# Transformer layer with convolution, dilated attention and top-4 mixture of experts

A Trainium2 kernel in Tile, and a series of changes to it. Each change is traced through the code, then its result is given.

A front phase streams weights through five-slot `wpool`, computes the gated convolution on VectorE while TensorE runs projections and attention, then applies the output projection, a layer norm and the router. The router ranks experts by load, and `plan()` packs the 32-row blocks of each rank into groups of four. For each group `slots` finds token indices and gathers rows from `x1d` by indirect DMA, `xpose` transposes them, `expert` runs the gate, up and down matmuls, and `combine` adds the result into `acc`. Rows beyond a rank's capacity are handled by a dynamic loop, after which a second layer norm writes the output. Dependencies between tiles are tracked and turned into semaphores, and each tile waits at its first write for a slot of its tag.

## The inputs

The reference program's inputs, by name, type and shape:

~~~text
x: float32 [1, 512, 1024]
positions: int32 [1, 512]
w_in: float32 [1, 1024, 2560]
conv_w: float32 [1, 31, 512]
conv_b: float32 [1, 512]
conv_ln_g: float32 [1, 512]
conv_ln_b: float32 [1, 512]
conv_pw_w: float32 [1, 512, 512]
conv_pw_b: float32 [1, 512]
w_out: float32 [1, 1024, 1024]
ln1_g: float32 [1, 1024]
ln1_b: float32 [1, 1024]
router_w: float32 [1, 1024, 32]
router_b: float32 [1, 32]
exp_w_gate: float32 [1, 32, 1024, 1024]
exp_b_gate: float32 [1, 32, 1024]
exp_w_up: float32 [1, 32, 1024, 1024]
exp_b_up: float32 [1, 32, 1024]
exp_w_down: float32 [1, 32, 1024, 1024]
exp_b_down: float32 [1, 32, 1024]
ln2_g: float32 [1, 1024]
ln2_b: float32 [1, 1024]
~~~

## The kernel

This version passes the check below.

~~~python
import math
from contextlib import ExitStack
import concourse.bass as bass
import concourse.tile as tile
from concourse import mybir
from concourse.bass import ds
from concourse._compat import with_exitstack
F32 = mybir.dt.float32
F32R = mybir.dt.float32r
BF = mybir.dt.bfloat16
I32 = mybir.dt.int32
U32 = mybir.dt.uint32
AF = mybir.ActivationFunctionType
OP = mybir.AluOpType
AX = mybir.AxisListType
T, D, H, E, NE, TOPK = 512, 1024, 8, 64, 32, 4
TT, KT = T // 128, D // 128
DC = 512
KW = 31
EPS = 1e-5
ALPHA = float(2.0 ** 0.25)
LIMIT, SALPHA = 7.0, 1.702
BIG = 65536.0
NBLK = [4] + [4] * 7 + [3] * 8 + [2] * 14 + [1] * 2
def plan():
    by = {n: [p for p in range(1, NE) if NBLK[p] == n] for n in (4, 3, 2, 1)}
    seq = [0]
    for _ in range(7):
        seq += [by[4].pop(0), by[2].pop(0)]
    for _ in range(4):
        seq += [by[3].pop(0), by[3].pop(0), by[2].pop(0)]
    seq += by[2] + by[1]
    rows, n = [], 0
    for p in seq:
        rows.append((p, [((n + b) // 4, (n + b) % 4) for b in range(NBLK[p])]))
        n += NBLK[p]
    return rows, -(-n // 4)
C_ID, C_MASK, C_INVF, C_TRI, C_IOTA1, C_IOTA32 = 0, 128, 640, 672, 800, 1312
C_QOFF, C_P1, C_EID, C_KEYC, C_KEYR, C_HI, C_CAP, CN = 1344, 1345, 1346, 1347, 1348, 1380, 1384, 1416
def shape_constants():
    import numpy as np
    c = np.zeros((128, CN), np.float32)
    p = np.arange(128)
    c[:, C_ID:C_ID + 128] = np.eye(128)
    dlt = p[:, None] + 384 - np.arange(512)[None, :]
    mult = ((dlt <= 128) * 1 + (dlt % 4 == 0) * 1 + (dlt % 16 == 0) * 1) * (dlt >= 0)
    c[:, C_MASK:C_MASK + 512] = np.where(mult > 0, np.log(np.maximum(mult, 1)), -1e30)
    c[:, C_INVF:C_INVF + 32] = 10000.0 ** (-np.arange(0, 64, 2, dtype=np.float64) / 64)
    c[:, C_TRI:C_TRI + 128] = p[:, None] < p[None, :]
    c[:, C_IOTA1:C_IOTA1 + 512] = np.arange(1, 513)
    c[:, C_IOTA32:C_IOTA32 + 32] = np.arange(32)
    c[:, C_QOFF] = p // 32 - 4
    c[:, C_P1] = p + 1
    c[:, C_EID] = p % 32
    c[:, C_KEYC] = 31 - p % 32 + BIG * (p % 32 == 0)
    c[:, C_KEYR:C_KEYR + 32] = 31 - np.arange(32) + BIG * (np.arange(32) == 0)
    c[:, C_HI:C_HI + 4] = 128 * np.arange(4)
    c[:, C_CAP:C_CAP + 32] = 32 * np.array(NBLK)
    return c
@with_exitstack
def tile_layer(ctx: ExitStack, tc: tile.TileContext, x, positions, w_in, conv_w, conv_b, conv_ln_g,
               conv_ln_b, conv_pw_w, conv_pw_b, w_out, ln1_g, ln1_b, router_w, router_b, exp_w_gate,
               exp_b_gate, exp_w_up, exp_b_up, exp_w_down, exp_b_down, ln2_g, ln2_b, cst_d, out,
               stop=None, dbg=None):
    nc = tc.nc
    V, S, P, G, SP = nc.vector, nc.scalar, nc.tensor, nc.gpsimd, nc.sync
    PSUM = bass.MemoryType.PSUM
    NW, NWB = 5, 2
    per = ctx.enter_context(tc.tile_pool(name="per", bufs=1))
    wpool = ctx.enter_context(tc.tile_pool(name="wts", bufs=NW))
    dram = ctx.enter_context(tc.tile_pool(name="scr", bufs=1, space=bass.MemoryType.DRAM))
    ctx.enter_context(tc.manual_schedule())
    stream, got = [], {}
    def win(name, c0):
        def f():
            t = wpool.tile([128, KT, 512], F32, name="wt")
            SP.dma_start(t, w_in[0, :, c0:c0 + 512].rearrange("(k p) f -> p k f", p=128))
            got[name] = t
        return f
    def wpw():
        t = wpool.tile([128, 4, 512], F32, name="wt")
        SP.dma_start(t, conv_pw_w[0].rearrange("(k p) f -> p k f", p=128))
        got["pw"] = t
    def wout(i):
        def f():
            t = wpool.tile([128, 4, 1024], F32, name="wt")
            SP.dma_start(t, w_out[0, i * 512:(i + 1) * 512, :].rearrange("(k p) f -> p k f", p=128))
            got["wo", i] = t
        return f
    stream += [("a", f) for f in (win("gt", 512), win("a", 0), win("q", 1024), win("k", 1536),
                                  win("v", 2048), wpw, wout(0), wout(1))]
    nxt = [0]
    made, freed = {"a": 0, "b": 0}, {"a": 0, "b": 0}
    size = {"a": NW, "b": NWB}
    def advance(ring=None):
        if ring:
            freed[ring] += 1
        while nxt[0] < len(stream):
            r, f = stream[nxt[0]]
            if made[r] - freed[r] >= size[r]:
                break
            f()
            made[r] += 1
            nxt[0] += 1
    cst = per.tile([128, CN], F32, name="cst")
    S.dma_start(cst, cst_d)
    acc = per.tile([128, TT, D], F32, name="acc")
    for tt in range(TT):
        SP.dma_start(acc[:, tt], x[0, tt * 128:(tt + 1) * 128, :])
    advance()
    def bc(ap, n):
        return bass.AP(tensor=ap.tensor, offset=ap.offset, ap=[[0, 128], [1, n]])
    ident = cst[:, C_ID:C_ID + 128]
    identb = per.tile([128, 128], BF, name="identb")
    V.tensor_copy(identb, ident)
    tri = per.tile([128, 128], BF, name="tri")
    V.tensor_copy(tri, cst[:, C_TRI:C_TRI + 128])
    onesb = per.tile([128, 128], BF, name="onesb")
    V.memset(onesb, 1.0)
    x1d = dram.tile([T * 4, 256], F32, name="x1d")
    fr = ExitStack()
    fp = fr.enter_context(tc.tile_pool(name="front", bufs=1))
    fw = fr.enter_context(tc.tile_pool(name="fwork", bufs=2))
    pg = fr.enter_context(tc.tile_pool(name="pg", bufs=3, space=PSUM))
    pS = fr.enter_context(tc.tile_pool(name="pS", bufs=2, space=PSUM))
    pT = fr.enter_context(tc.tile_pool(name="pT", bufs=2, space=PSUM))
    pO = fr.enter_context(tc.tile_pool(name="pO", bufs=1, space=PSUM))
    cw = fp.tile([36, DC], F32, name="cw")
    S.dma_start(cw[0:KW], conv_w[0])
    for i, v in enumerate((conv_b, conv_ln_g, conv_ln_b, conv_pw_b)):
        S.dma_start(cw[KW + i:KW + i + 1], v)
    posi = fp.tile([128, TT], I32, name="posi")
    S.dma_start(posi, positions[0].rearrange("(t p) -> p t", p=128))
    rw = fp.tile([128, 8, NE], F32, name="rw")
    rsrc = router_w[0].rearrange("(h l q c) e -> l q c h e", h=2, l=4, q=4, c=32)
    for l in range(4):
        for q in range(4):
            S.dma_start(rw[l * 32:(l + 1) * 32, 2 * q:2 * q + 2, :], rsrc[l, q])
    rb = fp.tile([128, NE], F32, name="rb")
    S.dma_start(rb, bc(router_b, NE))
    posf = fp.tile([128, TT], F32, name="posf")
    V.tensor_copy(posf, posi)
    rt = fw.tile([128, 4, TT, 32], F32, name="t1", bufs=1)
    ang, kk, sn, cs = (rt[:, i] for i in range(4))
    V.tensor_tensor(ang, cst[:, None, C_INVF:C_INVF + 32].to_broadcast([128, TT, 32]),
                    posf[:, :, None].to_broadcast([128, TT, 32]), OP.mult)
    MAGIC = 12582912.0
    V.tensor_scalar(kk, ang, 1.0 / (2 * math.pi), MAGIC, op0=OP.mult, op1=OP.add)
    V.tensor_scalar(kk, kk, MAGIC, None, op0=OP.subtract)
    for cpart in (6.28125, 0.0019350051879882812, 3.0199159819540e-07):
        V.scalar_tensor_tensor(ang, kk, -cpart, ang, op0=OP.mult, op1=OP.add)
    PI_DN = 3.1415925
    V.tensor_scalar(ang, ang, PI_DN, -PI_DN, op0=OP.min, op1=OP.max)
    V.scalar_tensor_tensor(kk, ang, -1.0, ang, op0=OP.mult, op1=OP.max)
    hpi = fp.tile([128, 1], F32, name="hpi")
    V.memset(hpi, math.pi / 2)
    S.activation(sn, ang, AF.Sin)
    S.activation(cs, kk, AF.Sin, bias=hpi, scale=-1.0)
    rot = {}
    for nm, sc in (("q", 0.125), ("k", 1.0)):
        co = fp.tile([128, TT, E], F32, name="co" + nm)
        si = fp.tile([128, TT, E], F32, name="si" + nm)
        for hf in range(2):
            V.tensor_scalar(co[:, :, hf * 32:(hf + 1) * 32], cs, sc, None, op0=OP.mult)
            V.tensor_scalar(si[:, :, hf * 32:(hf + 1) * 32], sn, sc if hf else -sc, None, op0=OP.mult)
        rot[nm] = (co, si)
    cT = fp.tile([128, 4, 36], F32, name="cT")
    ps = pT.tile([128, 512], F32, name="pt")
    for c in range(4):
        P.transpose(ps[:, c * 36:c * 36 + 35], cw[0:35, c * 128:(c + 1) * 128], ident[0:35, 0:35])
    S.activation(cT[:, :, 0:35], ps[:, 0:144].rearrange("p (c k) -> p c k", c=4)[:, :, 0:35], AF.Copy)
    xT = fp.tile([128, KT, T], F32, name="xT")
    for tt in range(TT):
        for hf in range(2):
            ps = pg.tile([128, 4, 128], F32, name="pgt")
            for j in range(4):
                k = hf * 4 + j
                P.transpose(ps[:, j], acc[:, tt, k * 128:(k + 1) * 128], ident)
            dst = xT[:, hf * 4:hf * 4 + 4, tt * 128:(tt + 1) * 128]
            if hf:
                S.activation(dst, ps, AF.Copy)
            else:
                V.tensor_copy(dst, ps)
    PADW = KW - 1
    u = fp.tile([128, 4, PADW + T], F32, name="u")
    V.memset(u[:, :, 0:PADW], 0.0)
    cv = fp.tile([128, 4, T], F32, name="cv")
    convq = []
    def conv_op(c, j):
        if j == 0:
            V.tensor_scalar(cv[:, c], u[:, c, 0:T], cT[:, c, 0:1], cT[:, c, KW:KW + 1], op0=OP.mult,
                            op1=OP.add)
        else:
            V.scalar_tensor_tensor(cv[:, c], u[:, c, j:j + T], cT[:, c, j:j + 1], cv[:, c], op0=OP.mult,
                                   op1=OP.add)
    def conv(n):
        for _ in range(min(n, len(convq))):
            conv_op(*convq.pop(0))
    for c in range(4):
        pgt = pg.tile([128, T], F32, name="pgt")
        for k in range(KT):
            P.matmul(pgt, got["gt"][:, k, c * 128:(c + 1) * 128], xT[:, k], start=(k == 0), stop=(k == KT - 1))
        sg = fw.tile([128, T], F32, name="sg")
        S.activation(sg, pgt, AF.Sigmoid)
        pa = pg.tile([128, T], F32, name="pgt")
        for k in range(KT):
            P.matmul(pa, got["a"][:, k, c * 128:(c + 1) * 128], xT[:, k], start=(k == 0), stop=(k == KT - 1))
        V.tensor_tensor(u[:, c, PADW:PADW + T], pa, sg, OP.mult)
        convq += [(c, j) for j in range(KW)]
        conv(22)
    advance("a")
    advance("a")
    qT = fp.tile([128, 4, T], F32, name="qT")
    kTt = fp.tile([128, 4, T], F32, name="kTt")
    vt = fp.tile([128, TT, DC], F32, name="vt")
    def proj(tt):
        tok = slice(tt * 128, (tt + 1) * 128)
        for nm, dst in (("q", qT), ("k", kTt), ("v", None)):
            ps = pg.tile([128, 512], F32, name="pgt")
            for k in range(KT):
                P.matmul(ps, xT[:, k, tok], got[nm][:, k], start=(k == 0), stop=(k == KT - 1))
                if k == KT // 2 - 1:
                    yield
            if nm == "v":
                S.activation(vt[:, tt], ps, AF.Copy)
                yield
                return
            co, si = rot[nm]
            t1 = fw.tile([128, H, E], F32, name="t1", bufs=1)
            t2 = fw.tile([128, H, E], F32, name="t2", bufs=1)
            pv = ps.rearrange("p (h e) -> p h e", h=H)
            V.tensor_tensor(t1, pv, co[:, tt:tt + 1, :].to_broadcast([128, H, E]), OP.mult)
            V.tensor_tensor(t2[:, :, 0:32], pv[:, :, 32:64],
                            si[:, tt:tt + 1, 0:32].to_broadcast([128, H, 32]), OP.mult)
            V.tensor_tensor(t2[:, :, 32:64], pv[:, :, 0:32],
                            si[:, tt:tt + 1, 32:64].to_broadcast([128, H, 32]), OP.mult)
            V.tensor_tensor(t1, t1, t2, OP.add)
            yield
            pt = pT.tile([128, 4, 128], F32, name="pt")
            for j in range(4):
                P.transpose(pt[:, j], t1[:, 2 * j:2 * j + 2, :].rearrange("p h e -> p (h e)"), ident)
            S.activation(dst[:, :, tok], pt, AF.Copy)
            yield
    def att(tt):
        n = (tt + 1) * 128
        tok = slice(tt * 128, n)
        mask = cst[:, C_MASK + (3 - tt) * 128:C_MASK + 512]
        po = pO.tile([128, 4, 128], F32, name="po")
        PP = {}
        def score(h):
            r = slice((h % 2) * 64, (h % 2) * 64 + 64)
            ps = pS.tile([128, 512], F32, name="ps")
            P.matmul(ps[:, 0:n], qT[r, h // 2, tok], kTt[r, h // 2, 0:n], start=True, stop=True)
            s = fw.tile([128, 512], F32, name="s")
            st = fw.tile([128, 4], F32, name="st", bufs=4)
            V.tensor_tensor_reduce(out=s[:, 0:n], in0=ps[:, 0:n], in1=mask, scale=1.0, scalar=-3e38,
                                   op0=OP.add, op1=OP.max, accum_out=st[:, 0:1])
            V.tensor_scalar(st[:, 1:2], st[:, 0:1], -1.0, None, op0=OP.mult)
            S.activation(s[:, 0:n], s[:, 0:n], AF.Exp, bias=st[:, 1:2], accum_out=st[:, 2:3])
            PP[h] = (s, st)
        def trans(h):
            s, st = PP[h]
            V.reciprocal(st[:, 3:4], st[:, 2:3])
            V.tensor_scalar(s[:, 0:n], s[:, 0:n], st[:, 3:4], None, op0=OP.mult)
            pt = pT.tile([128, 4, 128], F32, name="pt")
            for j in range(tt + 1):
                P.transpose(pt[:, j], s[:, j * 128:(j + 1) * 128], ident)
            pT_sb = fw.tile([128, 4, 128], F32, name="psb")
            S.activation(pT_sb[:, 0:tt + 1], pt[:, 0:tt + 1], AF.Copy)
            PP[h] = pT_sb
        def pv(h):
            pb = PP.pop(h)
            r = slice((h % 2) * 64, (h % 2) * 64 + 64)
            for j in range(tt + 1):
                P.matmul(po[r, h // 2], vt[:, j, h * E:(h + 1) * E], pb[:, j], start=(j == 0), stop=(j == tt))
        score(0)
        yield
        for h in range(H):
            if h + 1 < H:
                score(h + 1)
            yield
            trans(h)
            yield
            pv(h)
        S.activation(attT[:, :, tok], po, AF.Copy)
        yield
    def drive(main, fill, ratio=1.0, cv_n=0):
        m, f = list_steps(main), list_steps(fill)
        credit = 0.0
        for _ in m:
            conv(cv_n)
            credit += ratio
            while credit >= 1.0:
                credit -= 1.0
                next(f, None)
        for _ in f:
            conv(cv_n)
    def list_steps(g):
        return iter(g) if g is not None else iter(())
    attT = fp.tile([128, 4, T], F32, name="attT")
    drive(proj(0), None, cv_n=3)
    drive(att(0), proj(1), ratio=0.6, cv_n=1)
    drive(att(1), proj(2), ratio=0.6, cv_n=2)
    drive(att(2), proj(3), ratio=0.6, cv_n=2)
    conv(1000)
    for _ in range(3):
        advance("a")
    ones_c = fp.tile([128, 128], F32, name="ones_c")
    V.memset(ones_c, 1.0 / DC)
    epsc = fp.tile([128, 1], F32, name="epsc")
    V.memset(epsc, EPS)
    def convtail():
        pm = pg.tile([128, T], F32, name="pgt")
        for c in range(4):
            P.matmul(pm, ones_c, cv[:, c], start=(c == 0), stop=(c == 3))
        yield
        sq = []
        for c in range(4):
            V.tensor_tensor(cv[:, c], cv[:, c], pm, OP.subtract)
            q2 = fw.tile([128, T], F32, name="sg")
            S.activation(q2, cv[:, c], AF.Square)
            sq.append(q2)
            if c == 0:
                pvv = pg.tile([128, T], F32, name="pgt")
            P.matmul(pvv, ones_c, q2, start=(c == 0), stop=(c == 3))
            yield
        rs = fw.tile([128, T], F32, name="t1", bufs=1)
        S.activation(rs, pvv, AF.Sqrt, bias=epsc)
        V.reciprocal(rs, rs)
        for c in range(4):
            V.tensor_tensor(cv[:, c], cv[:, c], rs, OP.mult)
            S.activation(u[:, c, 0:T], cv[:, c], AF.Silu, bias=cT[:, c, KW + 2:KW + 3], scale=cT[:, c, KW + 1:KW + 2])
            yield
        for o in range(4):
            ps = pg.tile([128, T], F32, name="pgt")
            for k in range(4):
                P.matmul(ps, got["pw"][:, k, o * 128:(o + 1) * 128], u[:, k, 0:T], start=(k == 0), stop=(k == 3))
            S.activation(cv[:, o], ps, AF.Identity, bias=cT[:, o, KW + 3:KW + 4])
            yield
        advance()
    zs = xT.rearrange("p k t -> p (k t)").rearrange("p (a d) -> p a d", a=TT)
    def outp(tt):
        tok = slice(tt * 128, (tt + 1) * 128)
        z = zs[:, tt]
        st = fw.tile([128, 16], F32, name="lst")
        for hf in range(2):
            ps = pg.tile([128, 512], F32, name="pgt")
            for k in range(KT):
                P.matmul(ps, (cv[:, k, tok] if k < 4 else attT[:, k - 4, tok]), got["wo", k // 4][:, k % 4, hf * 512:(hf + 1) * 512],
                         start=(k == 0), stop=(k == KT - 1))
                if k % 4 == 3:
                    yield
            c = slice(hf * 512, (hf + 1) * 512)
            V.scalar_tensor_tensor(z[:, c], acc[:, tt, c], ALPHA, ps, op0=OP.mult, op1=OP.add)
            V.bn_stats(st[:, hf * 6:hf * 6 + 6], z[:, c])
        V.bn_aggr(st[:, 12:14], st[:, 0:12])
        S.activation(st[:, 14:15], st[:, 13:14], AF.Sqrt, bias=epsc)
        V.reciprocal(st[:, 14:15], st[:, 14:15])
        V.scalar_tensor_tensor(z, z, st[:, 12:13], g1, op0=OP.subtract, op1=OP.mult)
        zv = z.rearrange("p (b q c) -> p q b c", b=8, q=4)
        bv = b1.rearrange("p (b q c) -> p q b c", b=8, q=4)
        for q in range(4):
            V.scalar_tensor_tensor(acc[:, tt, q * 256:(q + 1) * 256].rearrange("p (b c) -> p b c", b=8),
                                   zv[:, q], st[:, 14:15], bv[:, q], op0=OP.mult, op1=OP.add)
        SP.dma_start(x1d[tt * 512:(tt + 1) * 512, :].rearrange("(p q) c -> p (q c)", q=4), acc[:, tt])
        yield
    def seq(*gs):
        for g in gs:
            yield from g
    drive(att(3), convtail(), ratio=0.8)
    kf = kTt.rearrange("p k t -> p (k t)")
    g1, b1 = kf[:, 0:D], kf[:, D:2 * D]
    S.dma_start(g1, bc(ln1_g, D))
    S.dma_start(b1, bc(ln1_b, D))
    rTs = qT.rearrange("p k t -> p (k t)").rearrange("p (a m t) -> p a m t", a=2, m=8)
    vf = vt.rearrange("p k t -> p (k t)")
    bdn, t0 = vf[:, 0:D], vf[:, D:2 * D]
    V.memset(bdn, 0.0)
    S.dma_start(bdn[0:NE], exp_b_down[0])
    rk1 = per.tile([128, TT, NE], F32, name="rk1")
    aux = per.tile([128, TT, NE, 5], BF, name="aux")
    V.tensor_copy(aux[:, :, :, 0], cst[:, C_HI:C_HI + 4][:, :, None].to_broadcast([128, TT, NE]))
    V.tensor_copy(aux[:, :, :, 1], cst[:, C_P1:C_P1 + 1][:, :, None].to_broadcast([128, TT, NE]))
    MG = fp.tile([128, TT, 4, NE], BF, name="MG")
    mrep = fp.tile([128, TT, 4, NE], BF, name="mrep")
    MGT = fp.tile([128, TT, 128], BF, name="MGT")
    GT = u[:, 0, 0:T]
    V.memset(GT, 0.0)
    def router(tt):
        tok = slice(tt * 128, (tt + 1) * 128)
        rT = rTs[:, tt % 2]
        for hf in range(2):
            pt = pT.tile([128, 4, 128], F32, name="pt")
            for j in range(4):
                m = hf * 4 + j
                P.transpose(pt[:, j], acc[:, tt, m * 128:(m + 1) * 128], ident)
            if hf:
                S.activation(rT[:, 4:8], pt, AF.Copy)
            else:
                V.tensor_copy(rT[:, 0:4], pt)
        ps = pS.tile([128, 512], F32, name="ps")
        for m in range(8):
            P.matmul(ps[:, 0:NE], rT[:, m], rw[:, m], start=(m == 0), stop=(m == 7))
        L = fw.tile([128, NE], F32, name="L")
        V.tensor_tensor(L, ps[:, 0:NE], rb, OP.add)
        v8 = fw.tile([128, 8], F32, name="v8")
        V.max(v8, L)
        i8 = fw.tile([128, 8], U32, name="i8")
        V.max_index(i8, v8, L)
        sm = fw.tile([128, 16], F32, name="sm")
        V.tensor_scalar(sm[:, 0:1], v8[:, 0:1], -1.0, None, op0=OP.mult)
        S.activation(sm[:, 4:8], v8[:, 0:4], AF.Exp, bias=sm[:, 0:1], accum_out=sm[:, 1:2])
        V.tensor_copy(sm[:, 8:12], i8[:, 0:4])
        ohk = fw.tile([128, 4, NE], F32, name="ohk")
        V.tensor_tensor(ohk, cst[:, None, C_IOTA32:C_IOTA32 + NE].to_broadcast([128, 4, NE]),
                        sm[:, 8:12][:, :, None].to_broadcast([128, 4, NE]), OP.is_equal)
        msk = fw.tile([128, 3, NE], F32, name="msk")
        V.tensor_reduce(msk[:, 0], ohk.rearrange("p k e -> p e k"), axis=AX.X, op=OP.add)
        V.tensor_copy(MG[:, tt, 0], msk[:, 0])
        V.tensor_copy(mrep[:, tt], msk[:, 0:1].to_broadcast([128, 4, NE]))
        V.reciprocal(sm[:, 2:3], sm[:, 1:2])
        V.tensor_scalar(sm[:, 4:8], sm[:, 4:8], sm[:, 2:3], None, op0=OP.mult)
        V.tensor_tensor(ohk, ohk, sm[:, 4:8][:, :, None].to_broadcast([128, 4, NE]), OP.mult)
        V.tensor_reduce(msk[:, 1], ohk.rearrange("p k e -> p e k"), axis=AX.X, op=OP.add)
        V.tensor_copy(MG[:, tt, 1], msk[:, 1])
        V.tensor_tensor(msk[:, 2], msk[:, 1], MG[:, tt, 1], OP.subtract)
        V.tensor_copy(MG[:, tt, 2], msk[:, 2])
        V.tensor_tensor(MG[:, tt, 3], msk[:, 2], MG[:, tt, 2], OP.subtract)
        pt = pT.tile([128, 128], F32, name="pt")
        P.transpose(pt[0:NE, 0:128], msk[:, 1], ident)
        S.activation(GT[0:NE, tok], pt[0:NE], AF.Copy)
        ptb = pT.tile([128, 128], BF, name="pt")
        P.transpose(ptb, MG[:, tt].rearrange("p a e -> p (a e)"), identb)
        V.tensor_copy(MGT[:, tt], ptb)
    for tt in range(TT):
        for _ in outp(tt):
            pass
        if tt:
            router(tt - 1)
    advance("a")
    advance("a")
    if stop == "front":
        SP.dma_start(dbg["x1"].rearrange("(t p) d -> p t d", p=128), acc)
        fr.close()
        return
    router(TT - 1)
    pc = pg.tile([128, 64], F32, name="pgt")
    for tt in range(TT):
        P.matmul(pc[:, 0:NE], onesb, MG[:, tt, 0], start=(tt == 0), stop=(tt == TT - 1))
    for tt in range(TT):
        P.matmul(pc[:, NE:NE + 1], mrep[:, tt].rearrange("p a e -> p (a e)"), onesb[:, 0:1], start=(tt == 0),
                 stop=(tt == TT - 1))
    key = fp.tile([128, 3 * NE], F32, name="key")
    V.scalar_tensor_tensor(key[:, 0:NE], pc[:, 0:NE], 32.0, cst[:, C_KEYR:C_KEYR + NE], op0=OP.mult, op1=OP.add)
    V.scalar_tensor_tensor(key[:, 64:65], pc[:, NE:NE + 1], 32.0, cst[:, C_KEYC:C_KEYC + 1], op0=OP.mult, op1=OP.add)
    V.tensor_scalar(key[:, NE:2 * NE], key[:, 0:NE], key[:, 64:65], 0.0, op0=OP.is_gt, op1=OP.add,
                    accum_out=key[:, 65:66])
    perm = per.tile([128, NE], BF, name="perm")
    V.tensor_scalar(perm, cst[:, C_IOTA32:C_IOTA32 + NE], key[:, 65:66], None, op0=OP.is_equal)
    bd = fp.tile([128, 4, NE], BF, name="bd")
    V.memset(bd, 0.0)
    for j in range(4):
        V.tensor_copy(bd[j * 32:(j + 1) * 32, j], perm[j * 32:(j + 1) * 32])
    eidb = fp.tile([128, 1], BF, name="eidb")
    V.tensor_copy(eidb, cst[:, C_EID:C_EID + 1])
    pe = pS.tile([128, 512], F32, name="ps")
    P.matmul(pe[0:1, 0:NE], eidb[0:NE], perm[0:NE], start=True, stop=True)
    eidf = per.tile([1, NE], F32, name="eidf")
    V.tensor_copy(eidf, pe[0:1, 0:NE])
    eidi = per.tile([1, NE], I32, name="eidi")
    V.tensor_copy(eidi, eidf)
    pp = pg.tile([128, TT, 4, NE], F32, name="pgt")
    for tt in range(TT):
        P.matmul(pp[:, tt].rearrange("p a e -> p (a e)"), MGT[:, tt], bd.rearrange("p a e -> p (a e)"), start=True,
                 stop=True)
    mp = fp.tile([128, TT, NE], BF, name="mp")
    V.tensor_copy(mp, pp[:, :, 0])
    V.tensor_copy(aux[:, :, :, 2:5].rearrange("p t e j -> p t j e"), pp[:, :, 1:4])
    pr = pg.tile([128, TT, NE], F32, name="pgt")
    for tt in range(TT):
        P.matmul(pr[:, tt], tri, mp[:, tt], start=True, stop=(tt == 0))
        for i in range(tt):
            P.matmul(pr[:, tt], onesb, mp[:, i], start=False, stop=(i == tt - 1))
    V.scalar_tensor_tensor(rk1, pr, 1.0, mp, op0=OP.add, op1=OP.mult)
    selr = per.tile([128, NE, 32], BF, name="selr")
    V.tensor_copy(selr, perm[:, :, None].to_broadcast([128, NE, 32]))
    ov = per.tile([128, 4, NE], F32, name="ov")
    pcs = pS.tile([128, 512], F32, name="ps")
    for tt in range(TT):
        P.matmul(pcs[:, 0:NE], onesb, mp[:, tt], start=(tt == 0), stop=(tt == TT - 1))
    cap = cst[:, C_CAP:C_CAP + NE]
    V.tensor_tensor(ov[:, 0], pcs[:, 0:NE], cap, OP.subtract)
    V.tensor_scalar(ov[:, 1], ov[:, 0], 0.0, None, op0=OP.is_gt)
    for r in range(1, 4):
        V.scalar_tensor_tensor(ov[:, 1], ov[:, 0], 128.0 * r, ov[:, 1], op0=OP.is_gt, op1=OP.add)
    V.tensor_copy(ov[:, 2], ov[:, 1])
    for sft in (1, 2, 4, 8, 16):
        V.tensor_copy(ov[:, 3], ov[:, 2])
        V.tensor_tensor(ov[:, 2, sft:NE], ov[:, 3, sft:NE], ov[:, 3, 0:NE - sft], OP.add)
    V.tensor_tensor(ov[:, 1], ov[:, 2], ov[:, 1], OP.subtract)
    nit = per.tile([1, 1], I32, name="nit")
    V.tensor_copy(nit, ov[0:1, 2, NE - 1:NE])
    bdp = bdn.rearrange("p (b q c) -> p q b c", b=8, q=4)
    for tt in range(TT):
        for hf in range(2):
            ps = pg.tile([128, 512], F32, name="pgt")
            P.matmul(ps, GT[:, tt * 128:(tt + 1) * 128], bdp[:, 2 * hf:2 * hf + 2], start=True, stop=True)
            c = slice(hf * 512, (hf + 1) * 512)
            V.scalar_tensor_tensor(acc[:, tt, c], acc[:, tt, c], ALPHA, ps, op0=OP.mult, op1=OP.add)
    bT = per.tile([96, 2, D], BF, name="bT")
    for gu, src in enumerate((exp_b_gate, exp_b_up)):
        for j in range(3):
            S.dma_start(t0[j * 32:(j + 1) * 32], src[0])
        V.tensor_copy(bT[:, gu], t0[0:96])
        V.tensor_tensor(t0[0:96], t0[0:96], bT[:, gu], OP.subtract)
        for j in (1, 2):
            V.tensor_copy(bT[j * 32:(j + 1) * 32, gu], t0[j * 32:(j + 1) * 32])
        V.tensor_tensor(t0[64:96], t0[64:96], bT[64:96, gu], OP.subtract)
        V.tensor_copy(bT[64:96, gu], t0[64:96])
    fr.close()
    mo = ExitStack()
    wpb = mo.enter_context(tc.tile_pool(name="wtsb", bufs=NWB))
    mw = mo.enter_context(tc.tile_pool(name="mw", bufs=2))
    gd = mo.enter_context(tc.tile_pool(name="gd", bufs=4, space=PSUM))
    cb = mo.enter_context(tc.tile_pool(name="cb", bufs=3, space=PSUM))
    sl = mo.enter_context(tc.tile_pool(name="sl", bufs=1, space=PSUM))
    iota1 = cst[:, C_IOTA1:C_IOTA1 + T]
    i1b = mw.tile([128, 128], BF, name="i1b", bufs=1)
    V.tensor_copy(i1b, cst[:, C_IOTA1:C_IOTA1 + 128])
    def expert_loads(tag, e):
        def gu_piece(c):
            def f():
                ei = e()
                t = wpool.tile([128, 2, 2, D], F32, name="wt")
                for gu, src in enumerate((exp_w_gate, exp_w_up)):
                    SP.dma_start(t[:, :, gu], src[0, ei, c * 256:(c + 1) * 256, :].rearrange(
                        "e (k p) f -> p (e k) f", p=128))
                got[tag, "gu", c] = t
            return f
        def dn_piece(c):
            def f():
                ei = e()
                t = wpb.tile([128, 4, D], F32, name="wb")
                SP.dma_start(t, exp_w_down[0, ei, c * 512:(c + 1) * 512, :].rearrange(
                    "e (k p) f -> p (e k) f", p=128))
                got[tag, "dn", c] = t
            return f
        return [("a", gu_piece(c)) for c in range(4)] + [("b", dn_piece(c)) for c in range(2)]
    def slots(g, members, rank, auxp):
        oh = mw.tile([128, TT, 128], BF, name="oh")
        used = sum(m[2] for m in members)
        if used < 4:
            V.memset(oh[:, :, used * 32:128], 0.0)
        for p, r0, nr, b0 in members:
            for tt in range(TT):
                V.tensor_scalar(oh[:, tt, r0 * 32:(r0 + nr) * 32], i1b[:, b0 * 32:(b0 + nr) * 32], rank(p, tt), None,
                                op0=OP.is_equal)
        ps = sl.tile([128, 32], F32, name="sl")
        for tt in range(TT):
            P.matmul(ps[:, 0:2], oh[:, tt], auxp(members[0][0], tt)[:, 0:2], start=(tt == 0), stop=(tt == TT - 1))
        for p, r0, nr, b0 in members:
            for r in range(r0, r0 + nr):
                for tt in range(TT):
                    for q in range(4):
                        P.matmul(ps[q * 32:(q + 1) * 32, 4 + 5 * r:9 + 5 * r], oh[:, tt, r * 32:(r + 1) * 32], auxp(p, tt),
                                 start=(tt == 0), stop=(tt == TT - 1))
        ss = mw.tile([128, 32], F32, name="ss")
        V.tensor_copy(ss[:, 0:2], ps[:, 0:2])
        V.tensor_copy(ss[:, 4:4 + 5 * used], ps[:, 4:4 + 5 * used])
        sv = ss[:, 4:24].rearrange("p (r j) -> p r j", j=5)[:, 0:used]
        tk = mw.tile([128, 16], F32, name="tk", bufs=4)
        V.tensor_tensor(tk[:, 0:1], ss[:, 0:1], ss[:, 1:2], OP.add)
        V.tensor_tensor(tk[:, 4:4 + used], sv[:, :, 0], sv[:, :, 1], OP.add)
        V.tensor_scalar(tk[:, 4:4 + used], tk[:, 4:4 + used], 4.0, cst[:, C_QOFF:C_QOFF + 1], op0=OP.mult, op1=OP.add)
        idx = mw.tile([128, 4], I32, name="idx", bufs=3)
        V.tensor_scalar(idx[:, 0:used], tk[:, 4:4 + used], 0.0, None, op0=OP.max)
        V.tensor_reduce(tk[:, 8:8 + used], sv[:, :, 2:5], axis=AX.X, op=OP.add)
        xg = mw.tile([128, 4, 256], F32, name="xg")
        for r in range(used):
            G.indirect_dma_start(out=xg[:, r], out_offset=None, in_=x1d[:, :],
                                 in_offset=bass.IndirectOffsetOnAxis(ap=idx[:, r:r + 1], axis=0))
        return dict(xg=xg, tk=tk, used=used)
    def xpose(st):
        st["xT"] = mw.tile([128, 4, 8, 32], F32, name="xTg")
        n = st["used"]
        V.transpose(st["xT"][:, 0:n].rearrange("p r b t -> p (r b t)"), st["xg"][:, 0:n].rearrange("p r c -> p (r c)"))
    def swiglu(st, r, ps):
        if "hT" not in st:
            st["hT"] = mw.tile([128, 4, 8, 32], F32, name="hT")
        gm = mw.tile([128, 256], F32, name="gm")
        um = mw.tile([128, 256], F32, name="um")
        sg = mw.tile([128, 256], F32, name="sg")
        V.tensor_scalar(gm, ps[:, 0], LIMIT, None, op0=OP.min)
        S.activation(sg, gm, AF.Sigmoid, scale=SALPHA)
        V.tensor_scalar(um, ps[:, 1], LIMIT, -LIMIT, op0=OP.min, op1=OP.max)
        V.scalar_tensor_tensor(um, um, 1.0, gm, op0=OP.add, op1=OP.mult)
        V.scalar_tensor_tensor(um, um, st["tk"][:, 8 + r:9 + r], sg, op0=OP.mult, op1=OP.mult)
        V.transpose(st["hT"][:, r].rearrange("p b t -> p (b t)"), um)
    def expert(tag, rows, sel, fill):
        ps = [gd.tile([128, 2, 256], F32, name="gd") for _ in rows]
        bv = bT.rearrange("p g (b q c) -> p g b q c", b=8, q=4)
        for c in range(4):
            w = got[tag, "gu", c].rearrange("p k g (b q c) -> p k g b q c", b=8, q=4)
            for i, (st, r) in enumerate(rows):
                if c == 0:
                    for q in range(4):
                        P.matmul(ps[i][q * 32:(q + 1) * 32], sel[0:96], bv[:, :, :, q], start=True, stop=False)
                for k in range(2):
                    for q in range(4):
                        P.matmul(ps[i][q * 32:(q + 1) * 32], st["xT"][:, r, c * 2 + k], w[:, k, :, :, q], start=False,
                                 stop=(c == 3 and k == 1))
                if c == 3:
                    swiglu(st, r, ps[i])
            advance("a")
            fill()
        units, i = [], 0
        while i < len(rows):
            st, r = rows[i]
            if r % 2 == 0 and i + 1 < len(rows) and rows[i + 1] [0] is st:
                units.append((st, r, 2))
                i += 2
            else:
                units.append((st, r, 1))
                i += 1
        ds_ = [gd.tile([128, 512], F32, name="gd") for _ in units]
        for c in range(2):
            w = got[tag, "dn", c].rearrange("p k (b q c) -> p k q b c", b=8, q=4)
            for u_, (st, r, n) in enumerate(units):
                d = ds_[u_]
                for k in range(4):
                    kw = dict(start=(c == 0 and k == 0), stop=(c == 1 and k == 3))
                    for j in range(4):
                        if n == 2:
                            P.matmul(d[j * 32:(j + 1) * 32], st["hT"][:, r + j % 2, c * 4 + k],
                                     w[:, k, 2 * (j // 2):2 * (j // 2) + 2], **kw)
                        else:
                            P.matmul(d[j * 32:(j + 1) * 32, 0:256], st["hT"][:, r, c * 4 + k], w[:, k, j], **kw)
            advance("b")
        for u_, (st, r, n) in enumerate(units):
            if "y" not in st:
                st["y"] = mw.tile([128, D], F32, name="y")
            d, y = ds_[u_], st["y"]
            if n == 2:
                for hf in range(2):
                    S.activation(y[r * 32:r * 32 + 64, hf * 512:(hf + 1) * 512], d[hf * 64:hf * 64 + 64], AF.Copy)
            else:
                for q in range(4):
                    S.activation(y[r * 32:r * 32 + 32, q * 256:(q + 1) * 256], d[q * 32:q * 32 + 32, 0:256], AF.Copy)
    def combine(st):
        y, n = st["y"], st["used"]
        cg = mw.tile([128, T], F32R, name="cg", bufs=1)
        V.tensor_scalar(cg, iota1, st["tk"][:, 0:1], None, op0=OP.is_equal)
        if n < 4:
            V.memset(y[n * 32:128], 0.0)
        yh = mw.tile([128, D], F32R, name="yh", bufs=1)
        yl = mw.tile([128, D], F32R, name="yl", bufs=1)
        V.tensor_copy(yh, y)
        V.tensor_tensor(yl, y, yh.bitcast(F32), OP.subtract)
        for tt in range(TT):
            for hf in range(2):
                c = slice(hf * 512, (hf + 1) * 512)
                ps = cb.tile([128, 512], F32, name="cb")
                P.matmul(ps, cg[:, tt * 128:(tt + 1) * 128], yh[:, c], start=True, stop=False)
                P.matmul(ps, cg[:, tt * 128:(tt + 1) * 128], yl[:, c], start=False, stop=True)
                V.tensor_tensor(acc[:, tt, c], acc[:, tt, c], ps, OP.add)
            yield
    order, ngrp = plan()
    members = [[] for _ in range(ngrp)]
    for p, rows in order:
        for b, (g, r) in enumerate(rows):
            if members[g] and members[g][-1][0] == p:
                q_, r0, nr, b0 = members[g][-1]
                members[g][-1] = (p, r0, nr + 1, b0)
            else:
                members[g].append((p, r, 1, b))
    def place_expert(p):
        reg = []
        def f():
            if not reg:
                reg.append(SP.value_load(eidi[0:1, p:p + 1], min_val=0, max_val=NE - 1) if p else 0)
            return ds(reg[0], 1)
        return f
    for p, rows in order:
        stream += expert_loads(p, place_expert(p))
    advance()
    GS, combs = {}, []
    def need(g):
        if g < ngrp and g not in GS:
            GS[g] = slots(g, members[g], lambda p, tt: rk1[:, tt, p:p + 1], lambda p, tt: aux[:, tt, p])
    def fill():
        while combs:
            if next(combs[0], 0) is None:
                return
            combs.pop(0)
    def last_group(i):
        return order[min(i, NE - 1)][1][-1][0]
    for g in range(last_group(0) + 1):
        need(g)
        xpose(GS[g])
    done = 0
    for i, (p, rows) in enumerate(order):
        for g in range(last_group(i + 1) + 1):
            need(g)
        expert(p, [(GS[g], r) for g, r in rows], selr[:, p], fill)
        for g in range(last_group(i + 1) + 1):
            if "xT" not in GS[g]:
                xpose(GS[g])
        while done < ngrp and (i + 1 == NE or order[i + 1][1][0][0] > done):
            combs.append(combine(GS[done]))
            done += 1
    n_it = nc.values_load(nit[0:1, 0:1], min_val=0, max_val=64)
    while combs:
        fill()
    ctr = mw.tile([128, 1], F32, name="ctr", bufs=1)
    V.memset(ctr, 0.0)
    with tc.For_i(0, n_it, 1):
        se = mw.tile([128, 4, NE], F32, name="se", bufs=1)
        V.tensor_scalar(se[:, 0], ov[:, 1], ctr, None, op0=OP.is_le)
        V.scalar_tensor_tensor(se[:, 0], ov[:, 2], ctr, se[:, 0], op0=OP.is_gt, op1=OP.mult)
        V.tensor_scalar(se[:, 1], ov[:, 1], ctr, -128.0, op0=OP.subtract, op1=OP.mult)
        V.tensor_tensor(se[:, 1], se[:, 1], cap, OP.add)
        V.tensor_tensor(se[:, 1], se[:, 1], se[:, 0], OP.mult)
        lr = mw.tile([128, 16], F32, name="lr", bufs=1)
        V.tensor_reduce(lr[:, 0:1], se[:, 1], axis=AX.X, op=OP.add)
        t3 = mw.tile([128, 5, NE], F32, name="t3", bufs=1)
        ax = mw.tile([128, TT, 5], BF, name="ax", bufs=1)
        axf = mw.tile([128, TT, 5], F32, name="axf", bufs=1)
        for tt in range(TT):
            V.tensor_tensor(t3[:, 0], rk1[:, tt], se[:, 0], OP.mult)
            V.tensor_reduce(lr[:, 4 + tt:5 + tt], t3[:, 0], axis=AX.X, op=OP.add)
        V.tensor_scalar(lr[:, 4:8], lr[:, 4:8], lr[:, 0:1], None, op0=OP.subtract)
        for tt in range(TT):
            V.tensor_tensor(t3, aux[:, tt].rearrange("p e j -> p j e"), se[:, 0:1].to_broadcast([128, 5, NE]), OP.mult)
            V.tensor_reduce(axf[:, tt], t3, axis=AX.X, op=OP.add)
        V.tensor_copy(ax, axf)
        V.tensor_tensor(se[:, 2], perm, se[:, 0], OP.mult)
        V.tensor_reduce(lr[:, 1:2], se[:, 2], axis=AX.X, op=OP.add)
        sel = mw.tile([128, 32], BF, name="sel", bufs=1)
        V.tensor_copy(sel, lr[:, 1:2].to_broadcast([128, 32]))
        V.tensor_tensor(se[0:1, 3], eidf, se[0:1, 0], OP.mult)
        V.tensor_reduce(lr[0:1, 2:3], se[0:1, 3], axis=AX.X, op=OP.add)
        ei = mw.tile([1, 1], I32, name="ei", bufs=1)
        V.tensor_copy(ei, lr[0:1, 2:3])
        V.tensor_scalar(ctr, ctr, 1.0, None, op0=OP.add)
        reg = SP.value_load(ei[0:1, 0:1], min_val=0, max_val=NE - 1)
        st = slots(0, [(0, 0, 4, 0)], lambda p, tt: lr[:, 4 + tt:5 + tt], lambda p, tt: ax[:, tt])
        xpose(st)
        for k_ in ("a", "b"):
            made[k_] = freed[k_] = 0
        stream[:] = expert_loads("loop", lambda: ds(reg, 1))
        nxt[0] = 0
        advance()
        expert("loop", [(st, r) for r in range(4)], sel, lambda: None)
        for _ in combine(st):
            pass
    g2 = mw.tile([128, D], F32, name="xg")
    S.dma_start(g2, bc(ln2_g, D))
    b2 = mw.tile([128, D], F32, name="xTg")
    S.dma_start(b2, bc(ln2_b, D))
    eps2 = mw.tile([128, 1], F32, name="eps2", bufs=1)
    V.memset(eps2, EPS)
    gv = g2.rearrange("p (b q c) -> p q b c", b=8, q=4)
    bv = b2.rearrange("p (b q c) -> p q b c", b=8, q=4)
    for tt in range(TT):
        st = mw.tile([128, 16], F32, name="lst")
        for hf in range(2):
            V.bn_stats(st[:, hf * 6:hf * 6 + 6], acc[:, tt, hf * 512:(hf + 1) * 512])
        V.bn_aggr(st[:, 12:14], st[:, 0:12])
        S.activation(st[:, 14:15], st[:, 13:14], AF.Sqrt, bias=eps2)
        V.reciprocal(st[:, 14:15], st[:, 14:15])
        o = mw.tile([128, D], F32, name="y")
        ov_ = o.rearrange("p (b q c) -> p q b c", b=8, q=4)
        for q in range(4):
            av = acc[:, tt, q * 256:(q + 1) * 256].rearrange("p (b c) -> p b c", b=8)
            V.scalar_tensor_tensor(av, av, st[:, 12:13], gv[:, q], op0=OP.subtract, op1=OP.mult)
            V.scalar_tensor_tensor(ov_[:, q], av, st[:, 14:15], bv[:, q], op0=OP.mult, op1=OP.add)
        SP.dma_start(out[0, tt * 128:(tt + 1) * 128, :], o)
    mo.close()
_INS = ['x', 'positions', 'w_in', 'conv_w', 'conv_b', 'conv_ln_g', 'conv_ln_b', 'conv_pw_w', 'conv_pw_b', 'w_out',
        'ln1_g', 'ln1_b', 'router_w', 'router_b', 'exp_w_gate', 'exp_b_gate', 'exp_w_up', 'exp_b_up', 'exp_w_down',
        'exp_b_down', 'ln2_g', 'ln2_b']
def kernel(**inputs):
    import numpy as np
    import concourse.bacc as bacc
    from concourse.bass_utils import run_bass_kernel_spmd
    nc = bacc.Bacc("TRN2", target_bir_lowering=False, num_devices=1)
    arrays, args = {}, []
    def give(name, a):
        arrays[f"in_{name}_dram"] = a
        args.append(nc.dram_tensor(f"in_{name}_dram", a.shape, mybir.dt.from_np(a.dtype), kind="ExternalInput").ap())
    for name in _INS:
        give(name, np.ascontiguousarray(inputs[name]))
    give("shape_constants", shape_constants())
    args.append(nc.dram_tensor("out_0_dram", (1, T, D), F32, kind="ExternalOutput").ap())
    with tile.TileContext(nc) as tc:
        tile_layer(tc, *args)
    r = run_bass_kernel_spmd(nc, [arrays], core_ids=[0])
    return r.results[0]["out_0_dram"]
~~~

## The check

Each version is built for the chip and then run in the instruction-level simulator with its race detector on. The run must end, and the outputs must be finite and agree with the reference within bounds. A version can fail by a data race (a PSUM bank conflict among them), a semaphore race, a deadlock, NaN or inf, wrong values, a read of memory that it has not written, or a refusal by the build. The simulator fills memory that was never written with NaN and refuses most reads of bytes that still belong to an earlier tile. Tile gives a tile its slot at its first write; tiles of one tag take their slots in the order in which the code first writes them, while other ready work may be reordered; a deadlock over slots is found when the kernel is built.

## Change 1, to the kernel above

~~~diff
--- before.py
+++ after.py
@@ -24,12 +24,15 @@
 NBLK = [4] + [4] * 7 + [3] * 8 + [2] * 14 + [1] * 2
 def plan():
     by = {n: [p for p in range(1, NE) if NBLK[p] == n] for n in (4, 3, 2, 1)}
-    seq = [0]
-    for _ in range(7):
-        seq += [by[4].pop(0), by[2].pop(0)]
-    for _ in range(4):
-        seq += [by[3].pop(0), by[3].pop(0), by[2].pop(0)]
-    seq += by[2] + by[1]
+    units = {4: [[p] for p in by[4]], 6: [by[3][i:i + 2] for i in range(0, len(by[3]), 2)], 2: [[p] for p in by[2]]}
+    seq, work = [0], 4
+    while any(units.values()):
+        mean = sum(NBLK) / NE
+        pick = min((n for n in units if units[n]),
+                   key=lambda n: abs(work + n - mean * (len(seq) + len(units[n][0]))))
+        seq += units[pick].pop(0)
+        work += pick
+    seq += by[1]
     rows, n = [], 0
     for p in seq:
         rows.append((p, [((n + b) // 4, (n + b) % 4) for b in range(NBLK[p])]))
~~~

The change replaces the fixed expert order in plan() with a greedy one that keeps the running block count near the mean, keeping three-block experts in pairs. Two things are to be checked: whether the groups live at once under the new order fit the bufs of tk, xg, xTg, hT and y, and whether expert() places every block correctly in y for the new row positions.

`mean` is 86/32 = 2.6875. The greedy choice yields 0, 16, 17, 8, 9, 18, 10, 11, 19, 12, 13, 20, 14, 15, 21, 1, 22, 23, 2, 24, 25, 3, 26, 27, 4, 28, 29, 5, 6, 7, then 30, 31. A pair and its two-block follower fill two groups exactly, so only 9, 11, 13 and 15 straddle a boundary. When `slots` runs for group 3, before expert 8, live `tk` tiles are those of groups 1, 2 and 3: three of four, also the maximum elsewhere. Each `xg` but group 0's, which is transposed before the loop, is transposed right after the expert before which `slots` filled it. Expert 9 first writes `hT` and `y` of group 3; group 1's `xT` and `hT` were last read by expert 17, and its `y` by the `combine` issued inside expert 8. Two slots suffice.

Expert 9 has rows 3 | 0, 1. Row 3 is odd, so it is a unit of one and its quarters go to `y[96:128]`. Rows 0 and 1 form a unit of two: `j % 2` picks the row, `j // 2` the half, matching the `hf` copies. Expert 8 splits into 0, 1 and a lone 2. Every block lands on its own 32 partitions.

Verdict: it passes the check.

Result: the version passed the check.

## Change 2, to the kernel above

~~~diff
--- before.py
+++ after.py
@@ -568,7 +568,7 @@
         V.tensor_copy(ss[:, 0:2], ps[:, 0:2])
         V.tensor_copy(ss[:, 4:4 + 5 * used], ps[:, 4:4 + 5 * used])
         sv = ss[:, 4:24].rearrange("p (r j) -> p r j", j=5)[:, 0:used]
-        tk = mw.tile([128, 16], F32, name="tk", bufs=4)
+        tk = mw.tile([128, 16], F32, name="tk", bufs=3)
         V.tensor_tensor(tk[:, 0:1], ss[:, 0:1], ss[:, 1:2], OP.add)
         V.tensor_tensor(tk[:, 4:4 + used], sv[:, :, 0], sv[:, :, 1], OP.add)
         V.tensor_scalar(tk[:, 4:4 + used], tk[:, 4:4 + used], 4.0, cst[:, C_QOFF:C_QOFF + 1], op0=OP.mult, op1=OP.add)
@@ -584,9 +584,9 @@
         st["xT"] = mw.tile([128, 4, 8, 32], F32, name="xTg")
         n = st["used"]
         V.transpose(st["xT"][:, 0:n].rearrange("p r b t -> p (r b t)"), st["xg"][:, 0:n].rearrange("p r c -> p (r c)"))
+        st["hT"] = mw.tile([128, 4, 8, 32], F32, name="hT")
+        st["y"] = mw.tile([128, D], F32, name="y")
     def swiglu(st, r, ps):
-        if "hT" not in st:
-            st["hT"] = mw.tile([128, 4, 8, 32], F32, name="hT")
         gm = mw.tile([128, 256], F32, name="gm")
         um = mw.tile([128, 256], F32, name="um")
         sg = mw.tile([128, 256], F32, name="sg")
@@ -637,8 +637,6 @@
                             P.matmul(d[j * 32:(j + 1) * 32, 0:256], st["hT"][:, r, c * 4 + k], w[:, k, j], **kw)
             advance("b")
         for u_, (st, r, n) in enumerate(units):
-            if "y" not in st:
-                st["y"] = mw.tile([128, D], F32, name="y")
             d, y = ds_[u_], st["y"]
             if n == 2:
                 for hf in range(2):
~~~

The change lowers tk from four buffers to three and moves the tile() calls for hT and y from swiglu and expert into xpose. Two things are to be checked: whether a fourth tk is first written only after an earlier group's combine has been issued, and whether the first writes of hT and y still come in an order their two slots can serve.

A group's `tk` is last read where `combine` builds `cg`, in the first `fill()` after the group's last expert. Group 0 belongs to expert 0, group 1 to expert 1, group 2 to experts 16 and 2, group 3 to 2 and 17. `slots` for group 2 precedes expert 1, so three tiles fill three slots. Expert 1 then issues `combine(GS[0])`, and the fourth tile, group 3's, is written before expert 16. Lateness would need two consecutive straddling experts; the straddlers 2, 4, 6, 8, 10, 12 and 14 are each followed by one inside a single group.

The moved tile() calls write nothing, and a slot is given at the first write. That is still `V.transpose(st["hT"][:, r]` in `swiglu` for `hT` and the ScalarE copies after the down matmuls for `y`. Expert 2 first writes group 3's tiles; group 1's `hT` was last read in expert 1, and its `y` by the `combine` inside expert 16. `xpose` precedes every `expert` call on a group, in the dynamic loop too, so both keys exist.

Verdict: it passes the check.

Result: the version passed the check.

## Change 3, to the kernel above

~~~diff
--- before.py
+++ after.py
@@ -154,7 +154,9 @@
     V.scalar_tensor_tensor(kk, ang, -1.0, ang, op0=OP.mult, op1=OP.max)
     hpi = fp.tile([128, 1], F32, name="hpi")
     V.memset(hpi, math.pi / 2)
+    sn = fw.tile([128, TT, 32], F32, name="sn", bufs=1)
     S.activation(sn, ang, AF.Sin)
+    cs = fw.tile([128, TT, 32], F32, name="cs", bufs=1)
     S.activation(cs, kk, AF.Sin, bias=hpi, scale=-1.0)
     rot = {}
     for nm, sc in (("q", 0.125), ("k", 1.0)):
~~~

The change gives sn and cs their own one-buffer tiles in fw instead of slices of rt, leaving ang and kk in rt. Two things are to be checked: whether fw with the two added tags fits in SBUF beside per, wpool and fp, and whether the loop filling rot reads the new sn and cs only after both Sin activations have written them.

Per partition, `per` takes 31,616 bytes, `wpool` 5 × 16,384 = 81,920, and `fp` 78,528 with each tile padded to 32 bytes. `fw` held 18,944: `t1` and `t2` once and `sg`, `s` and `psb` twice at 2,048, plus 2,560 of small tags. `sn` and `cs` are 4 × 32 fp32 values each, 512 bytes in one buffer; `rt` keeps its 2,048 because tag `t1` is that large anyway. The sum is 212,032 bytes. The Trainium skill's page "SBUF — State Buffer" gives 224 KiB less 16 KiB of descriptor scratch, about 208 KiB or 212,992 bytes, so the pools fit.

Each name is rebound before its `S.activation(..., AF.Sin` line, so ScalarE writes the new tiles in full, in the shape the slices had. The loop over `rot` comes later in the code; its `V.tensor_scalar` lines read `cs` and `sn` by those names, and the read-after-write on each tile gives VectorE a semaphore wait on the activation. The last two quarters of `rt` are now neither written nor read.

Verdict: it passes the check.

Result: the version passed the check.

## Change 4, to the kernel above

~~~diff
--- before.py
+++ after.py
@@ -145,6 +145,7 @@
     V.tensor_tensor(ang, cst[:, None, C_INVF:C_INVF + 32].to_broadcast([128, TT, 32]),
                     posf[:, :, None].to_broadcast([128, TT, 32]), OP.mult)
     MAGIC = 12582912.0
+    kk = fw.tile([128, TT, 32], F32, name="kk", bufs=1)
     V.tensor_scalar(kk, ang, 1.0 / (2 * math.pi), MAGIC, op0=OP.mult, op1=OP.add)
     V.tensor_scalar(kk, kk, MAGIC, None, op0=OP.subtract)
     for cpart in (6.28125, 0.0019350051879882812, 3.0199159819540e-07):
~~~

The change moves kk from a slice of rt into its own one-buffer tile in fw, allocated just before its first write. Two things are to be checked: whether the front-phase pools still fit in SBUF with the added kk tag, and whether every later use of kk, through the activation that writes cs, reads the new tile after it has been written.

The new `kk` is 4 × 32 fp32 values, 512 bytes per partition in one buffer. `rt` still needs 2,048 bytes, the size tag `t1` has in `proj` and `convtail` as well. `fw` therefore grows from 18,944 to 19,456 bytes. Beside it stand `per` with 31,616, `wpool` with 81,920 and `fp` with 78,528, a total of 211,520. The Trainium skill's page "SBUF — State Buffer" leaves about 208 KiB, 212,992 bytes, per partition on trn2, so the front phase fits.

`kk` is rebound before `V.tensor_scalar(kk, ang, 1.0 / (2 * math.pi), MAGIC, op0=OP.mult, op1=OP.add)`, which writes the whole tile. The subtraction of `MAGIC` works on it in place, the three `cpart` steps read it, and the `OP.max` line then overwrites it with the absolute angle. `S.activation(cs, kk, AF.Sin, bias=hpi, scale=-1.0)` reads that value. Every use names the same tile, so the tracked read-after-write and write-after-read dependencies order them, including the semaphore between VectorE and ScalarE. The second quarter of `rt` has no reader left.

Verdict: it passes the check.

Result: the version passed the check.

## Change 5, to the kernel above

~~~diff
--- before.py
+++ after.py
@@ -384,7 +384,7 @@
     MG = fp.tile([128, TT, 4, NE], BF, name="MG")
     mrep = fp.tile([128, TT, 4, NE], BF, name="mrep")
     MGT = fp.tile([128, TT, 128], BF, name="MGT")
-    GT = u[:, 0, 0:T]
+    GT = fp.tile([128, T], F32, name="GT")
     V.memset(GT, 0.0)
     def router(tt):
         tok = slice(tt * 128, (tt + 1) * 128)
~~~

The change makes GT a separate tile in fp instead of a view of u[:, 0, 0:T]. Two things are to be checked: whether fp with the added GT fits in SBUF beside per, wpool and fw, and whether all 128 partitions of GT hold zeros or router's gate values, with the memset ordered before router's writes, when the matmul with bdp reads them.

Per partition and padded to 32 bytes, `per` holds 31,616 bytes: `acc` 16,384, `cst` 5,664, `bT` 4,096 and 5,472 of small tiles. `wpool` is 5 × 16,384 = 81,920. `fp` held 78,528: `xT` 16,384, `u` 8,672, five tiles of 8,192 and 12,512 of others. A separate `GT` is 512 fp32 values, 2,048 bytes, making 80,576. `fw` needs `t1` and `t2` once and `sg`, `s` and `psb` twice at 2,048, plus 2,560, so 18,944 bytes or 18.5 KiB.

The Trainium skill's page "SBUF — State Buffer" gives 224 KiB less 16 KiB of scratch, about 208 KiB or 212,992 bytes. The first three pools take 194,112, which leaves at most 18,880 for `fw`, at least 64 bytes short. The pool "fwork" cannot be placed and the build refuses the kernel.

The contents of `GT` would be right: `V.memset(GT, 0.0)` covers 128 partitions, the `router` copies into `GT[0:NE, tok]` follow it on the same tile, and the matmul with `bdp` comes after both.

Verdict: the build refuses it.

Result: the version was refused by the build.

~~~text
ValueError: Not enough space for pool "fwork" with 18.5 kb per partition, max_allocated=0 in MemoryType.SB. There was 18.28125 kb per partition left
  Pool allocated at kernel.py:123
  line 796, in kernel: tile_layer(tc, *args)
~~~
